# A change to a kernel

A Trainium2 kernel in raw Bass. Each change is traced through the code before it is run; then its result is given, and at the end why.

## The inputs

From the reference program:

~~~python
D_MODEL = 2048
BATCH = 1
SEQ = 512
DEPTH = 1
DEC_BATCH = 8
DEC_SEQ = 8
PAST_LEN = 4096
PAGE_SIZE = 128
MIX_WIDTH = D_MODEL
GLA_WIDTH = 3 * MIX_WIDTH // 8
ML_WIDTH = 3 * MIX_WIDTH // 8
S5_WIDTH = MIX_WIDTH - GLA_WIDTH - ML_WIDTH
GLA_HEADS = 6
GLA_DV = GLA_WIDTH // GLA_HEADS
GLA_DK = GLA_DV // 2
GLA_RANK = 16
GLA_TAU = 16.0
GLA_CHUNK = 16
ML_HEADS = 6
ML_DH = ML_WIDTH // ML_HEADS
ML_CHUNK = 64
S5_CH = 16
S5_GROUPS = S5_WIDTH // S5_CH
S5_P = 64
PEER_HEADS = 8
PEER_DQ = 256
N_KEYS = 128
N_EXPERTS = N_KEYS * N_KEYS
PEER_TOPK = 16
PEER_BLOCK = 64
NORM_EPS = 1e-6
IN_SPLITS = (GLA_HEADS * GLA_DK, GLA_HEADS * GLA_DK, GLA_WIDTH, GLA_WIDTH, GLA_RANK,
             ML_WIDTH, ML_WIDTH, ML_WIDTH, ML_WIDTH, ML_HEADS, ML_HEADS, S5_WIDTH)
IN_COLS = 2 * GLA_HEADS * GLA_DK + 2 * GLA_WIDTH + GLA_RANK + 4 * ML_WIDTH + 2 * ML_HEADS + S5_WIDTH
kernel_name = 'hymba_gla_mlstm_s5_peer_adaln_step'
~~~

The reference program's inputs, by name, type and shape:

~~~text
x_prompt: float32 [1, 512, 2048]
x_sample: float32 [8, 8, 2048]
state_gla: float32 [1, 8, 6, 64, 128]
state_mlstm_c: float32 [1, 8, 6, 128, 128]
state_mlstm_n: float32 [1, 8, 6, 128]
state_mlstm_m: float32 [1, 8, 6]
state_s5_re: float32 [1, 8, 32, 64]
state_s5_im: float32 [1, 8, 32, 64]
c_prompt: float32 [1, 2048]
c_sample: float32 [8, 2048]
w_ada: float32 [1, 2048, 12288]
b_ada: float32 [1, 12288]
norm_gain: float32 [1, 2, 2048]
w_in: float32 [1, 2048, 5916]
gla_w_gate_up: float32 [1, 16, 384]
gla_b_gate: float32 [1, 384]
gla_norm_gain: float32 [1, 768]
ml_b_igate: float32 [1, 6]
ml_b_fgate: float32 [1, 6]
ml_norm_gain: float32 [1, 768]
s5_lambda_re: float32 [1, 32, 64]
s5_lambda_im: float32 [1, 32, 64]
s5_log_dt: float32 [1, 32]
s5_b_re: float32 [1, 32, 64, 16]
s5_b_im: float32 [1, 32, 64, 16]
s5_c_re: float32 [1, 32, 16, 64]
s5_c_im: float32 [1, 32, 16, 64]
s5_d: float32 [1, 32, 16]
s5_w_glu: float32 [1, 512, 512]
s5_b_glu: float32 [1, 512]
s5_norm_gain: float32 [1, 512]
w_out: float32 [1, 2048, 2048]
peer_w_q: float32 [1, 2048, 2048]
peer_sub_keys: float32 [1, 8, 2, 128, 128]
peer_u: float32 [1, 16384, 2048]
peer_v: float32 [1, 16384, 2048]
final_gain: float32 [2048]
~~~

## The kernel

This version passes the check below. Parts that the changes do not touch are left out, as marked.

~~~python
from contextlib import ExitStack
import numpy as np
import concourse.bass as bass
from concourse import mybir
ALU = mybir.AluOpType
ACT = mybir.ActivationFunctionType
AX = mybir.AxisListType
F32 = mybir.dt.float32
F32R = mybir.dt.float32r
U32 = mybir.dt.uint32
I32 = mybir.dt.int32
P = 128
D = 2048
KC = D // P
NSEQ, SLEN = 8, 8
TP, TS = 512, NSEQ * SLEN
T = TP + TS
HALF = T // 2
NT = 5
# ... lines 20 to 26 left out
PH, NK, TOPK = 8, 128, 16
TBLK = 32
TD = 384
RND = 8
# ... lines 31 to 33 left out
WT = 256
NCOND = 1 + NSEQ
Z_GG, Z_MO, Z_SU, Z_GQ, Z_GK, Z_MQ, Z_MK, Z_N = 0, 6, 12, 16, 19, 22, 28, 34
V_NG1, V_NG2, V_FG, V_BADA, V_GG, V_MG, V_SG, V_BGLU, V_SD, V_BG, V_LRE, V_LIM, V_LDT, V_N = (
# ... lines 38 to 42 left out
class Chain:
    def __init__(self, eng, sem):
        self.eng, self.sem, self.n, self.loop = eng, sem, 0, None
# ... lines 46 to 51 left out
    def enter(self, i, per):
        self.loop, self.start, self.per = i * per, self.n, per
    def leave(self, count):
        assert self.n - self.start == self.per, (self.n - self.start, self.per)
        self.n, self.loop = self.start + self.per * count, None
def build(nc, a, o):
    ctx = ExitStack()
    with ctx:
        def sb(name, cols, dt=F32, rows=P):
            return ctx.enter_context(nc.sbuf_tensor(name, [rows, cols], dt))
        def sem(name):
            return ctx.enter_context(nc.semaphore(name))
        ident, ones, iota = sb("ident", P), sb("ones", P), sb("iota", P)
        vec = sb("vec", V_N)
        modT = sb("modT", 96 * NCOND)
# ... lines 67 to 76 left out
        rstd = sb("rstd", T)
        gate_tmp = sb("gate_tmp", TS)[:, :]
        attw = sb("attw", 4 * P + 2 * TS)
        ada_rows = sb("ada_rows", 2 * WT)
        silu32, fold9 = sb("silu32", KC * 32), sb("fold9", 16)
        AR = 46720
        arena_at = nc.sbuf_base
        arena = sb("arena", AR)
        def rounded(name, off, n):
            assert off + n <= AR
            return nc.alloc_sbuf_tensor_at(name, [P, n], F32R, offset=arena_at + 4 * off)
        def at(off, n, rows=P):
            assert off + n <= AR
            return arena[0:rows, off:off + n]
        HT, RING, ZF = 0, KC * T, KC * T + 2 * KC * WT
        MV = ZF + Z_N * T
        SM = MV + NT * 768
        GV = SM + 3 * T
        MO = ZF + Z_MO * T
# ... lines 96 to 101 stand in the diff
        sq = at(GV, 2 * T).rearrange("p (b t) -> p b t", t=T)
        gvT, mvT = (at(x, NT * 768).rearrange("p (n c) -> p n c", c=768) for x in (GV, MV))
        wsmall = at(GV + 2 * T, KC * 70).rearrange("p (c n) -> p c n", n=70)
        rows = at(SM, 3 * T).rearrange("p (r t) -> p r t", t=T)
        mixT = zF[:, 0:KC, :]
# ... lines 107 to 116 left out
        g_wgu = rstd[0:16, 0:384]
# ... lines 118 to 140 left out
        n_rs = at(2 * T, 2 * T).rearrange("p (b t) -> p b t", t=T)
# ... lines 142 to 149 left out
        assert LATE + 10752 <= SM
# ... lines 151 to 157 left out
        s_rhosm = at(MO + 2952, 72)
        s_gl = zF[:, Z_SU:Z_SU + 4, :]
# ... lines 160 to 166 stand in the diff
        U0 = 2 * KC * T
        blk_raw = [at(U0 + 2 * D * s, D) for s in range(3)]
        blk_lo = [rounded(f"blk_lo{s}", U0 + 2 * D * s, D) for s in range(3)]
        blk_hi = [rounded(f"blk_hi{s}", U0 + 2 * D * s + D, D) for s in range(3)]
# ... lines 171 to 174 left out
        p_sc = at(C0, NT * 2 * PH * NK).rearrange("p (n c k) -> p n c k", n=NT, k=NK)
        R1 = C0 + NT * 2 * PH * NK
        p_keys = at(R1, 2 * PH * NK).rearrange("p (c n) -> p c n", n=NK)
# ... lines 178 to 213 left out
        xfin = at(10240, KC * T).rearrange("p (c t) -> p c t", t=T)
        sqf = at(26624, 2 * T).rearrange("p (b t) -> p b t", t=T)
        smp = at(28160, 4 * TS).rearrange("p (c b t) -> p c b t", c=4, t=SLEN)
        PS = ctx.enter_context(nc.psum_tensor("PS", [P, 4096], F32))
        def bank(n, lo=0, cols=512, rows_=P, base=0):
            return PS[base:base + rows_, 512 * n + lo:512 * n + lo + cols]
        def tail(pair):
            return bank(5, 192, TS) if pair == 1 else bank(1, TS * pair, TS)
        def flat(pair, cols=T):
            return PS[:, 1024 * pair:1024 * pair + cols]
        def split(pair):
            return PS[:, 1024 * pair:1024 * pair + 1024].rearrange("p (b t) -> p b t", b=2)[:, :, 0:HALF]
        def halves(ap):
            return ap.rearrange("p (b t) -> p b t", b=2)
        def seqs(ap):
            return ap.rearrange("p (b t) -> p b t", t=SLEN)
        gd = nc.dram_tensor("gate_scratch", (P, TD // TBLK, NK, TBLK), F32, kind="Internal").ap()
        ad = nc.dram_tensor("activation_scratch", (P, NK, T), F32, kind="Internal").ap()
        xd = nc.dram_tensor("x_scratch", (P, KC, T), F32, kind="Internal").ap()
        act_table = ad.rearrange("p i (t o) -> (p i t) o", o=1)
        v_table = a["peer_v"].rearrange("i p d -> (i p) d")
        cond_in, x_in, small_in = sem("cond_in"), sem("x_in"), sem("small_in")
        ring_in = [sem(f"ring{s}_in") for s in range(2)]
# ... lines 237 to 242 left out
        ada_made, ada_out, ada_turned = sem("ada_made"), sem("ada_out"), sem("ada_turned")
        prod_made, prod_out = sem("prod_made"), sem("prod_out")
# ... lines 245 to 251 stand in the diff
                                                               sem("gla_sm"), sem("gla_att"), sem("gla_attw"))
        gla_oout, gla_kvs, gla_states = sem("gla_oout"), sem("gla_kvs"), sem("gla_states")
# ... lines 254 to 262 left out
        hn_gate, hn_sq, hn_sum, hn_ms, hn_root, hn_out = (sem("hn_gate"), sem("hn_sq"), sem("hn_sum"), sem("hn_ms"),
                                                          sem("hn_root"), sem("hn_out"))
# ... lines 265 to 268 left out
        gla_oatt, s5_ldt = sem("gla_oatt"), sem("s5_ldt")
        s5_bu, s5_buout, s5_h, s5_y, s5_yout = (sem("s5_bu"), sem("s5_buout"), sem("s5_h"), sem("s5_y"),
# ... lines 271 to 278 stand in the diff
        oh_made, g_made, g_out = sem("oh_made"), sem("g_made"), sem("g_out")
        g_saved = [sem(f"stage{k}_saved") for k in range(2)]
# ... lines 281 to 287 left out
                                                                   sem("co_hi_made"), sem("co_lo_made"))
        ev_made, vp_made, acc_made = sem("ev_made"), sem("vp_made"), sem("acc_made")
# ... lines 290 to 296 stand in the diff
        A_END = [16 * (1 + len([n for n in range(NQ, NB_ALL) if n % 3 == k])) for k in range(3)]
        def co_step(n):
# ... lines 299 to 305 left out
        TILES = ([("f", n) for n in F_TILES[0:5]] + [("v", n) for n in V_TILES[0:3]] + [("f", n) for n in F_TILES[5:14]]
# ... lines 307 to 311 left out
        Y_Z, Y_ADA, Y_OUT, Y_END = 16, 16 + len(TILES), 48 + len(TILES), 56 + len(TILES)
        def ring_fills(y):
            return 16 * (y // 2 + 1)
# ... lines 315 to 323 left out
        def _(sp):
# ... lines 325 to 332 left out
            def load(y):
# ... lines 334 to 344 left out
                sp.dma_start(ring[y % 2], w.rearrange("p (c n) -> p c n", c=KC)).then_inc(ring_in[y % 2], 16)
            sp.dma_start(siluc[:, :], a["cT"]).then_inc(cond_in, 16)
            sp.dma_start(vec[:, :], a["vecs"]).then_inc(small_in, 16)
            sp.dma_start(gbias[:, :], a["gate_bias"]).then_inc(small_in, 16)
            sp.dma_start(m0[:, :], a["m0"]).then_inc(small_in, 16)
            sp.dma_start(xT, a["xT"]).then_inc(x_in, 16)
# ... lines 351 to 353 left out
            for lo, n, dst in ((0, 16, 0), (16, 6, 32), (22, 6, 64)):
                sp.dma_start(wsmall[:, :, dst:dst + n],
# ... lines 356 to 359 left out
            for k in range(2):
                for g in range(2):
                    sp.dma_start(s_B[64 * g:64 * g + 64, k, :, 16 * g:16 * g + 16], a["s5_b"][k, g]).then_inc(s5_in, 16)
# ... lines 363 to 369 stand in the diff
                if h >= 2:
                    sp.wait_ge(ml_stored[h % 2], 64 * (h // 2))
                cs = m_Cs[:, h % 2]
                sp.dma_start(cs[:, :, 0:P], a["state_c"][:, h].rearrange("b k v -> k b v")).then_inc(ml_state_in[h % 2], 16)
                sp.dma_start(cs[:, :, P], a["state_n"][h], allow_slow_non_contiguous=True).then_inc(ml_state_in[h % 2], 16)
            def store_ml(h):
                sp.wait_ge(ml_head, h + 1)
                cs = m_Cs[:, h % 2]
                sp.dma_start(o["c_p"][h], m_C[:, 3, 0:P]).then_inc(ml_stored[h % 2], 16)
                sp.dma_start(o["n_p"][:, h:h + 1], m_C[:, 3, P:P + 1], allow_slow_non_contiguous=True).then_inc(ml_stored[h % 2], 16)
                sp.dma_start(o["c_s"][:, h].rearrange("b k v -> k b v"), cs[:, :, 0:P]).then_inc(ml_stored[h % 2], 16)
                sp.dma_start(o["n_s"][h], cs[:, :, P], allow_slow_non_contiguous=True).then_inc(ml_stored[h % 2], 16)
# ... lines 382 to 394 left out
            load(Y_OUT)
            load(Y_OUT + 1)
            for k in range(2):
                sp.wait_ge(ml_stored[k], 64 * HEADS // 2)
            sp.wait_ge(m_stored, 32)
# ... lines 400 to 413 stand in the diff
                load_block(a["w_q"][n], n, n)
            for n in range(3, NQ + 2):
                sp.wait_ge(blk_made, n - 2)
                load_block(a["w_q"][n] if n < NQ else a["peer_ut"][n - NQ], n, n % 3)
            with sp.Fori(0, (NB_ALL - NQ - 2) // 3) as i:
# ... lines 419 to 443 left out
            for k in range(3, UNITS):
                load_value(k)
                for q in range(2, NK // 4):
# ... lines 447 to 453 stand in the diff
            sp.wait_ge(y_out, 64)
        @block.gpsimd
        def _(pool):
# ... lines 457 to 459 left out
            pool.affine_select(out=ident[:, :], in_=ident[:, :], compare_op=ALU.not_equal, fill=1.0, base=0,
# ... lines 461 to 463 left out
            step(pool.tensor_tensor(fold9[:, 0:NCOND], ident[:, 0:NCOND], ident[:, 32:32 + NCOND], ALU.add))
            step(pool.tensor_tensor(fold9[:, 0:NCOND], fold9[:, 0:NCOND], ident[:, 64:64 + NCOND], ALU.add))
            step(pool.tensor_tensor(fold9[:, 0:NCOND], fold9[:, 0:NCOND], ident[:, 96:96 + NCOND], ALU.add))
            pool.iota(iota[:, :], [[1, P]], base=0, channel_multiplier=0,
# ... lines 468 to 507 left out
            for p in range(3):
                if p:
                    pool.wait_ge(gla_stored, 32 * p)
                pool.dma_start(g_S0, a["state_gla"].rearrange("b (p q) v -> p q b v", q=P)[p]).then_inc(gla_state_in, 16)
                pool.wait_ge(gla_states, p + 1)
                pool.dma_start(o["gla_p"].rearrange("(p q) v -> p q v", q=P)[p], g_S[:, 0, :]).then_inc(gla_stored, 16)
                pool.dma_start(o["gla_s"].rearrange("b (p q) v -> p q b v", q=P)[p], g_S0).then_inc(gla_stored, 16)
            pool.wait_ge(gla_stored, 96)
            pool.wait_ge(s5_stored, 32)
            for h in range(HEADS):
                cs = m_Cs[:, h % 2]
# ... lines 519 to 522 left out
                pool.tensor_copy(m_nbs, cs[:, :, P:P + 1].broadcast_to([P, NSEQ, P])).then_inc(ml_spread, 1)
                pool.wait_ge(ml_kw, h + 1)
                pool.tensor_tensor(m_kwm, m_kw[0:TS, 4:5, :].broadcast_to([TS, NSEQ, P]),
                                   segm[:, :].unsqueeze(2).broadcast_to([TS, NSEQ, P]), ALU.mult).then_inc(ml_spread, 1)
# ... lines 527 to 532 left out
            def act_column(k, s):
                dst, idx = ((act3, aidx3), (act4, aidx4))[k]
# ... lines 535 to 556 left out
        def _(act):
            step = Chain(act, act_step)
            def square_chunks(src, dst, n0):
                for c in range(KC):
# ... lines 561 to 566 stand in the diff
                        act.wait_ge(ada_made, i * 2 + (s + 1))
                        act.wait_ge(ada_turned, i * 2 + (s + 1))
                        act.activation(ada_rows[:, WT * s:WT * s + WT], bank(2 * s + 1, 0, WT),
                                       ACT.Copy).then_inc(ada_out, 1)
            def ada_tile_out(u):
                act.wait_ge(ada_made, 16 + u + 1)
                act.wait_ge(ada_turned, 16 + u + 1)
                act.activation(ada_rows[:, WT * (u % 2):WT * (u % 2) + WT], bank(3, 0, WT),
                               ACT.Copy).then_inc(ada_out, 1)
            def root(n0):
                act.wait_ge(ms_made, n0 + 1)
                act.activation(rstd[:, :], rstd[:, :], ACT.Sqrt).then_inc(root_made, 1)
# ... lines 579 to 582 left out
            act.activation(silu32[:, :].rearrange("p (c n) -> p c n", n=32)[:, :, 0:NCOND],
                           siluc[:, :].rearrange("p (c n) -> p c n", n=NCOND), ACT.Silu).then_inc(silu_made, 1)
            act.wait_ge(x_in, 16)
# ... lines 586 to 589 left out
            act.wait_ge(small_in, 48)
            act.activation(s_par[:, 0], vec[:, V_LDT:V_LDT + 16], ACT.Exp).then_inc(s5_ldt, 1)
# ... lines 592 to 597 left out
            act.activation(rows[0:16, 0], PS[0:16, 3072:3072 + T], ACT.Copy).then_inc(small_out, 1)
# ... lines 599 to 602 left out
            def s5_turned():
                for k in range(2):
                    act.wait_ge(s5_bt, k + 1)
                    act.activation(s_BT[:, k].rearrange("p q c -> p (q c)"), bank(2 + k), ACT.Copy).then_inc(s5_ready, 1)
# ... lines 607 to 621 left out
            def gla_keys():
                for n in range(NT):
                    nr = P if n < 4 else TS
                    act.wait_ge(gla_tr, n + 1)
                    act.activation(g_kd[0:nr, n, :], bank(2 + n, 0, 384, nr), ACT.Copy).then_inc(gla_ktok, 1)
            def gla_values(p):
                act.wait_ge(gla_oatt, NT * (p + 1))
                for hh, zc in ((0, Z_GQ), (1, Z_GK)):
                    step(act.activation(zF[:, zc + p, 0:TP], bank(4 + hh), ACT.Copy))
                    act.activation(zF[:, zc + p, TP:T], bank(2 + hh, 256, TS), ACT.Copy).then_inc(gla_oout, 1)
            def ml_logs():
                act.wait_ge(gla_stored, 96)
# ... lines 634 to 645 left out
            def job_out(job, u):
# ... lines 647 to 649 left out
                if kind == "f":
                    act.activation(zF[:, 2 * n + j // 2, HALF * (j % 2):HALF * (j % 2) + HALF], bank(job % 2, 0, HALF),
                                   ACT.Copy).then_inc(z_out, 1)
                else:
                    nr = P if j < 4 else TS
                    lo = WT * (n % 3)
                    act.activation((gvT if n < 3 else mvT)[0:nr, j, lo:lo + WT], bank(job % 2, 0, WT, nr),
                                   ACT.Copy).then_inc(z_out, 1)
            for u in range(len(TILES)):
                for job in range(FIRST[u], FIRST[u + 1]):
                    if job == FIRST[11]:
                        act.wait_ge(s5_yout, 20)
                    if job == FIRST[17] - 2:
                        act.wait_ge(gla_stored, 96)
# ... lines 664 to 680 left out
            for h in range(HEADS):
                act.wait_ge(ml_bc, h + 1)
                act.activation(m_E[:, 0:TP], bank(2), ACT.Copy)
                act.activation(m_E[:, TP:T], tail(1), ACT.Copy).then_inc(ml_floor, 1)
# ... lines 685 to 690 left out
            act.activation(zF[:, Z_GG:Z_GG + 6], zF[:, Z_GG:Z_GG + 6], ACT.Silu).then_inc(hn_gate, 1)
            act.activation(zF[:, Z_MO:Z_MO + 6], zF[:, Z_MO:Z_MO + 6], ACT.Sigmoid).then_inc(hn_gate, 1)
# ... lines 693 to 696 left out
            for c in range(12 + 1):
# ... lines 698 to 701 left out
                if c >= 1:
                    act.wait_ge(hn_ms, c)
                    act.activation(n_rs[:, (c - 1) % 2], n_rs[:, (c - 1) % 2], ACT.Sqrt).then_inc(hn_root, 1)
                    if c <= 8:
                        ada_tile_out(24 + c - 1)
            act.wait_ge(s5_yout, 20)
            act.activation(s_gl, s_gl, ACT.Gelu_apprx_tanh).then_inc(s5_gelu, 1)
# ... lines 709 to 718 stand in the diff
            act.wait_ge(norm_made, 2)
            act.activation(h_hi[:, :], h2T[:, :], ACT.Copy).then_inc(h_hi_made, 1)
            def high(n, k, fills):
                act.wait_ge(blk_in[k], fills)
                act.activation(blk_hi[k][:, :], blk_raw[k], ACT.Copy).then_inc(blk_hi_made, 1)
            def query_out(n, k):
                act.wait_ge(blk_made, n + 1)
                act.wait_ge(sc_made, n + 1)
                act.activation(p_qT[:, k, T:T + TS], split(k)[:, 1, HALF - TS:HALF], ACT.Copy)
                act.activation(halves(p_qT[:, k, 0:T]), split(k), ACT.Copy).then_inc(blk_out, 1)
            def gelu_out(n, k, uses):
                act.wait_ge(blk_made, n + 1)
                act.wait_ge(a_saved[k], uses)
                act.activation(halves(actv[:, k]), split(k), ACT.Gelu_apprx_tanh).then_inc(blk_out, 1)
# ... lines 733 to 754 left out
            for n in range(NQ + 1, GB + 1):
# ... lines 756 to 761 left out
                if at_ == 0 and 0 <= t < 3:
                    act.wait_ge(sel_tr, t + 1)
                    act.activation(p_selT[:, :, P * t:P * t + P], bank(6, 0, 384).rearrange("p (r t) -> p r t", r=3),
                                   ACT.Copy).then_inc(sel_out, 1)
            with act.Fori(0, GL) as w:
                for u in range(16):
# ... lines 768 to 771 left out
                    act.activation(stage[k][:, :, 4 * (u % 8):4 * (u % 8) + 4].rearrange("p i t -> p t i"),
                                   bank(6 + u % 2).rearrange("p (t i) -> p t i", i=P), ACT.Copy).then_inc(g_out, 1)
# ... lines 774 to 792 left out
            def value_high(k):
# ... lines 794 to 796 left out
                act.activation(ev_hi[k % HIS][:, :], ev_raw[k % RAWS], ACT.Copy).then_inc(ev_hi_made, 1)
# ... lines 798 to 817 left out
            for c in range(KC):
                act.wait_ge(fin_made, c // 4 + 1)
                if c >= 2:
                    act.wait_ge(sq_used, 2 * KC + c - 1)
                act.activation(sqf[:, c % 2], xfin[:, c], ACT.Square).then_inc(sq_made, 1)
            root(2)
        @block.vector
        def _(dve):
            step = Chain(dve, dve_step)
            tt, ts, stt = dve.tensor_tensor, dve.tensor_scalar, dve.scalar_tensor_tensor
            mod = modT[:, :].rearrange("p (c n) -> p c n", n=NCOND)
            sc9 = scaleg[:, :].rearrange("p (c n) -> p c n", n=NCOND)
            def modulation(c0, n, at_, turns):
                dve.wait_ge(ada_turned, turns + 2)
                return tt(mod[:, c0:c0 + n], at_.rearrange("p (c n) -> p c n", n=NCOND),
                          vec[:, V_BADA + c0:V_BADA + c0 + n].unsqueeze(2).broadcast_to([P, n, NCOND]), ALU.add)
            def modulation_late(g):
                return modulation(32 + 16 * g, 16, bank(3, WT, 16 * NCOND), 16 + 8 * (g + 1))
            def inverse_root(n0, pair):
                dve.wait_ge(sq_used, KC * (n0 + 1))
                ts(rstd[:, :], flat(pair), 1.0 / D, EPS, ALU.mult, ALU.add).then_inc(ms_made, 1)
                dve.wait_ge(root_made, n0 + 1)
                step(dve.reciprocal(rstd[:, :], rstd[:, :]))
            def modulated(hT, src, gain, shift, scale):
                step(stt(sc9, mod[:, scale:scale + KC], 1.0,
                         vec[:, gain:gain + KC].unsqueeze(2).broadcast_to([P, KC, NCOND]), ALU.add, ALU.mult))
                step(tt(hT, src, rstd[:, :].unsqueeze(1).broadcast_to([P, KC, T]), ALU.mult))
                for c in range(KC):
                    ins = ts(hT[:, c, 0:TP], hT[:, c, 0:TP], sc9[:, c, 0:1], mod[:, shift + c, 0:1], ALU.mult, ALU.add)
                step(ins)
                hs = hT[:, :, TP:T].rearrange("p c (b t) -> p c b t", t=SLEN)
# ... lines 849 to 854 stand in the diff
            dve.wait_ge(small_in, 48)
            inverse_root(0, 3)
            ins = modulation(0, 32, bank(4, 0, 288), 16)
            step(ins)
            modulated(hT, xT, V_NG1, 0, 16).then_inc(norm_made, 1)
            dve.wait_ge(norm_made, 1)
            par = [s_par[:, k] for k in range(16)]
            lre, lim = vec[:, V_LRE:V_LRE + 16], vec[:, V_LIM:V_LIM + 16]
# ... lines 863 to 866 left out
            step(ts(par[11], par[11], ROUNDER, None, ALU.subtract))
            step(stt(par[12], par[11], -TWO_PI_HI, par[2], ALU.mult, ALU.add))
            step(stt(par[12], par[11], -TWO_PI_LO, par[12], ALU.mult, ALU.add))
# ... lines 870 to 926 left out
            for i in range(20):
# ... lines 928 to 979 left out
                if sample:
                    step(dve.tensor_copy(s_hn[:, 0, 4 * q:4 * q + 4, :], s_h[:, 0, :, SLEN - 1:TS:SLEN]))
                    dve.tensor_copy(s_hn[:, 1, 4 * q:4 * q + 4, :], s_h[:, 1, :, SLEN - 1:TS:SLEN]).then_inc(s5_h, 1)
# ... lines 983 to 1019 left out
            for p in range(3):
                dve.wait_ge(gla_kv, p + 1)
                if p:
                    dve.wait_ge(gla_oatt, NT * p)
                    dve.wait_ge(gla_stored, 32 * p)
# ... lines 1025 to 1030 left out
                dve.wait_ge(gla_state_in, 16 * (p + 1))
                tt(g_S0m, g_S0, g_sc[:, 0, p, 16:24].unsqueeze(2).broadcast_to([P, NSEQ, P]), ALU.mult)
                dve.wait_ge(gla_ktok, NT)
                tt(g_kdm, g_kd[0:TS, 4:5, P * p:P * p + P].broadcast_to([TS, NSEQ, P]),
                   segm[:, :].unsqueeze(2).broadcast_to([TS, NSEQ, P]), ALU.mult).then_inc(gla_sm, 1)
# ... lines 1036 to 1047 left out
                tt(g_S0, g_S0, PS[:, 3072:4096].rearrange("p (n c) -> p n c", c=P), ALU.add).then_inc(gla_states, 1)
# ... lines 1049 to 1079 left out
            cols = bank(0, 0, 60).rearrange("p (k n h) -> p k n h", k=2, h=H6)
# ... lines 1081 to 1084 left out
            for h in range(HEADS):
                cs = m_Cs[:, h % 2]
# ... lines 1087 to 1119 left out
                stt(m_E[:, 0:TP], bank(2), -1.0, m_E[:, 0:TP], ALU.mult, ALU.max)
                step(stt(m_E[:, TP:T], tail(1), -1.0, m_E[:, TP:T], ALU.mult, ALU.max))
# ... lines 1122 to 1126 left out
                for b in range(NSEQ):
                    ins = stt(cs[:, b], cs[:, b], m_dec[:, h, 4 + b:5 + b], bank((4, 6, 7)[b // 3], 129 * (b % 3), 129),
# ... lines 1129 to 1131 left out
            dve.wait_ge(hn_gate, 2)
            def head_out(c):
                dve.wait_ge(hn_root, c + 1)
                step(dve.reciprocal(n_rs[:, c % 2], n_rs[:, c % 2]))
                step(stt(n_rs[:, c % 2], raw_head(c), vec[:, V_GG + c:V_GG + c + 1], n_rs[:, c % 2], ALU.mult, ALU.mult))
                ins = tt(zF[:, c], n_rs[:, c % 2], zF[:, c], ALU.mult)
                ins.then_inc(hn_out, 1)
                dve.wait_ge(hn_out, c + 1)
            for c in range(12):
                dve.wait_ge(hn_sum, c + 1)
                ts(n_rs[:, c % 2], flat(2 * (c % 2)), 1.0 / P, EPS, ALU.mult, ALU.add).then_inc(hn_ms, 1)
# ... lines 1143 to 1147 left out
            for m in range(4):
                dve.wait_ge(s5_sig, m + 1)
# ... lines 1150 to 1156 stand in the diff
            step(dve.reciprocal(rstd[:, :], rstd[:, :]))
            for m in range(4):
                ins = stt(zF[:, Z_SU + m], s_sg[:, m], vec[:, V_SG + m:V_SG + m + 1], rstd[:, :], ALU.mult, ALU.mult)
# ... lines 1160 to 1180 stand in the diff
            dve.wait_ge(h_hi_made, 1)
            tt(h_lo[:, :], h2T[:, :], h_hi[:, :].bitcast(F32), ALU.subtract).then_inc(h_lo_made, 1)
            def low(n, k):
                dve.wait_ge(blk_hi_made, n + 1)
                tt(blk_lo[k][:, :], blk_raw[k], blk_hi[k][:, :].bitcast(F32), ALU.subtract).then_inc(blk_lo_made, 1)
            def score_out(c):
                dve.wait_ge(sc_made, c + 4)
                cs = slice(c, c + 1) if isinstance(c, int) else bass.ds(c, 1)
                dve.tensor_copy(p_sc[:, 0:4, cs, :].rearrange("p n c k -> p n (c k)"),
                                bank(6).rearrange("p (n k) -> p n k", k=NK)).then_inc(sc_out, 1)
                dve.tensor_copy(p_sc[:, 4, cs, :].rearrange("p c k -> p (c k)"), bank(7, 0, NK)).then_inc(sc_out, 1)
            low(0, 0)
            low(1, 1)
            with dve.Fori(0, NQ // 3) as i:
# ... lines 1195 to 1204 left out
            dve.wait_ge(sc_out, 4 * PH + 2)
# ... lines 1206 to 1209 left out
            for n in range(NT):
# ... lines 1211 to 1225 left out
                tt(p_tv, p_tv, mx.unsqueeze(2).broadcast_to([P, PH, TOPK]), ALU.subtract).then_inc(soft_in, 1)
# ... lines 1227 to 1302 left out
            def coefficient_low(n):
                dve.wait_ge(co_hi_made, n + 1)
                tt(co_lo[n % COS][:, :], ag_acts[n // 4 % 2][:, TD * (n % 4):TD * (n % 4) + TD],
                   co_hi[n % COS][:, :].bitcast(F32), ALU.subtract).then_inc(co_lo_made, 1)
            def add_half(m):
                for c in range(RND):
# ... lines 1309 to 1312 left out
                    dst, src = acc[:, RND * (m % 2) + c], bank((c + 6) % 8, 0, TD)
                    ins = dve.tensor_copy(dst, src) if m < 2 else tt(dst, dst, src, ALU.add)
                    ins.then_inc(acc_made, 1)
            def add_rows(s):
# ... lines 1317 to 1321 left out
                dst = acc_rows[1] if s < 64 else acc_rows[0]
# ... lines 1323 to 1336 left out
            for k in range(2, UNITS):
                value_low(k)
                for q in range(2, NK // 4):
                    if co_step(4 * q) - 2 == k:
                        coefficients(q)
                for n in range(3, NK):
                    if co_step(n) == k:
                        coefficient_low(n)
                if k % RND == 2 and k > RND:
                    add_half(k // RND - 1)
# ... lines 1347 to 1353 stand in the diff
            dve.wait_ge(acc_made, 2 * NK)
            for q in range(4):
                if q >= 2:
                    for c in range(4 * q, 4 * q + 4):
                        stt(xfin[:, c, 0:TD], acc[:, c], mod[:, 80 + c, 0:1], xfin[:, c, 0:TD], ALU.mult, ALU.add)
                dve.wait_ge(sp_turned, 4 * q + 4)
                ps = PS[:, 1024 * (q % 3):1024 * (q % 3) + 1024].rearrange("p (c t) -> p c t", c=4)
                step(tt(smp, ps[:, :, P:P + TS].rearrange("p c (b t) -> p c b t", t=SLEN),
                        mod[:, 80 + 4 * q:84 + 4 * q, 1:NCOND].unsqueeze(3).broadcast_to([P, 4, NSEQ, SLEN]), ALU.mult))
                for j in range(4):
                    c = 4 * q + j
                    stt(xfin[:, c, TD:TP], ps[:, j, 0:P], mod[:, 80 + c, 0:1], xfin[:, c, TD:TP], ALU.mult, ALU.add)
                tt(xfin[:, 4 * q:4 * q + 4, TP:T], xfin[:, 4 * q:4 * q + 4, TP:T],
                   smp.rearrange("p c b t -> p c (b t)"), ALU.add).then_inc(fin_made, 1)
                dve.wait_ge(fin_made, q + 1)
            inverse_root(2, 3)
            for c in range(KC):
                ins = stt(xfin[:, c], xfin[:, c], vec[:, V_FG + c:V_FG + c + 1], rstd[:, :], ALU.mult, ALU.mult)
                if c % 4 == 3:
                    ins.then_inc(y_made, 1)
        @block.tensor
        def _(pe):
# ... lines 1376 to 1395 left out
            def ada_tile(u):
# ... lines 1397 to 1401 left out
                if u < 32:
                    y = Y_ADA + u
                    pe.wait_ge(ring_in[y % 2], ring_fills(y))
# ... lines 1405 to 1409 left out
            with pe.Fori(0, 8) as i:
                for s in range(2):
                    pe.wait_ge(ring_in[s], i * 16 + 16)
# ... lines 1413 to 1431 left out
            def s5_inputs(i):
# ... lines 1433 to 1436 left out
                for k in range(2):
                    for j in range(4):
                        r = slice(32 * j, 32 * j + 32)
                        ins = mm(bank(2 + j, P * k, w), s_BT[r, k, q], zF[r, Z_SU + q, lo:lo + w],
                                 start=True, stop=True)
                ins.then_inc(s5_bu, 1)
            def s5_outputs(i):
# ... lines 1444 to 1448 left out
                for j in range(4):
                    for k in range(2):
                        ins = mm(bank(6 + i % 2, 0, w, 32, 32 * j), s_CT[:, k, 4 * q + j, :], s_hs[i % 2][:, k, j, 0:w],
# ... lines 1452 to 1458 stand in the diff
                    for lo, w in ((0, TP), (TP, TS)):
                        ins = mm(flat(p + 1)[:, lo:lo + w], g_wgu[:, P * p:P * p + P], rows[0:16, 0, lo:lo + w],
# ... lines 1461 to 1551 left out
            for u in range(len(TILES)):
# ... lines 1553 to 1555 left out
                pe.wait_ge(ring_in[y % 2], ring_fills(y))
# ... lines 1557 to 1636 left out
            for c in range(12):
# ... lines 1638 to 1640 left out
                for lo, w in ((0, TP), (TP, TS)):
                    ins = mm(flat(2 * (c % 2))[:, lo:lo + w], ones[:, :], n_sq[:, c % 2, lo:lo + w], start=True, stop=True)
# ... lines 1643 to 1648 left out
            for m in range(4):
                for lo, w in ((0, TP), (TP, TS)):
                    for c in range(4):
                        ins = mm(flat(m)[:, lo:lo + w], s_wg[:, c, P * m:P * m + P], s_gl[:, c, lo:lo + w],
                                 start=c == 0, stop=c == 3)
                ins.then_inc(s5_glu, 1)
            pe.wait_ge(s5_sig, 5)
            for lo, w in ((0, TP), (TP, TS)):
# ... lines 1657 to 1679 stand in the diff
                hi = blk_hi[k][:, :].rearrange("p (c n) -> p c n", n=P)
                lo = blk_lo[k][:, :].rearrange("p (c n) -> p c n", n=P)
                for x in range(2):
                    cols = slice(HALF * x, HALF * x + HALF)
                    for c in range(KC):
                        mm(split(k)[:, x], hi[:, c], h_part[0][:, c, cols], start=c == 0, stop=False)
                        mm(split(k)[:, x], hi[:, c], h_part[1][:, c, cols], start=False, stop=False)
                        ins = mm(split(k)[:, x], lo[:, c], h_part[0][:, c, cols], start=False, stop=c == KC - 1)
# ... lines 1688 to 1691 left out
            def scores(c, k):
                pe.wait_ge(blk_out, c + 4)
                pe.wait_ge(sc_out, c * 2 + 2)
# ... lines 1695 to 1698 left out
                ins.then_inc(sc_made, 1)
            def turn_selection(n):
                pe.wait_ge(sel_made, n + 1)
                pe.wait_ge(sc_out, 4 * PH + 2)
# ... lines 1703 to 1758 left out
            def turn_rows(c):
                slot = c % 12
                if c >= 12:
                    pe.wait_ge(fin_made, 1)
# ... lines 1763 to 1766 left out
            pe.wait_ge(acc_made, 2 * NK)
# ... lines 1768 to 1790 left out
    ins = {
        "cT": chunks(c.T).reshape(P, -1),
        "xT": chunks(x.T),
        "vecs": vecs(g["norm_gain"][0], g["norm_gain"][1], g["final_gain"], g["b_ada"], g["gla_norm_gain"],
                     g["ml_norm_gain"], g["s5_norm_gain"], g["s5_b_glu"], g["s5_d"], g["gla_b_gate"],
                     g["s5_lambda_re"], g["s5_lambda_im"], np.repeat(g["s5_log_dt"], S5P)),
# ... lines 1797 to 1838 left out
~~~

## The check

Each version is built for the chip and then run in the instruction-level simulator with its race detector on. The run must end, and the outputs must be finite and agree with the reference within bounds. A version can fail by a data race, a semaphore race, a deadlock, NaN or inf, wrong values, a read of memory that it has not written, or a refusal by the build. The simulator fills memory that was never written with NaN and refuses most reads of bytes that still belong to an earlier tile.

## Change 1, to the kernel above

~~~diff
--- before.py
+++ after.py
@@ -96,6 +96,7 @@
         LATE = ZF + Z_MQ * T
         LAST = ZF + (Z_N - 1) * T
         hT = at(HT, KC * T).rearrange("p (c t) -> p c t", t=T)
+        ring_flat = [at(RING + s * KC * WT, KC * WT) for s in range(2)]
         ring = [at(RING + s * KC * WT, KC * WT).rearrange("p (c n) -> p c n", c=KC) for s in range(2)]
         zF = at(ZF, Z_N * T).rearrange("p (c t) -> p c t", t=T)
         xT = at(ZF, KC * T).rearrange("p (c t) -> p c t", t=T)
@@ -160,7 +161,13 @@
         s_wg = at(ZF + (Z_GQ + 4) * T, 4 * 512).rearrange("p (c n) -> p c n", c=4)
         s_sg = at(ZF + (Z_GQ + 8) * T, 4 * T).rearrange("p (c t) -> p c t", t=T)
         xres = at(ZF + KC * T, KC * T).rearrange("p (c t) -> p c t", t=T)
-        sq2 = at(ZF, 2 * T).rearrange("p (b t) -> p b t", t=T)
+        sq2 = at(ZF + 32 * T, 2 * T).rearrange("p (b t) -> p b t", t=T)
+        mix_hi, mix_lo = rounded("mix_hi", HT, KC * T), rounded("mix_lo", ZF, KC * T)
+        mix_raw = nc.alloc_sbuf_tensor_at("mix_raw", [P, KC * T], F32, offset=arena_at + 4 * ZF)[:, :].rearrange(
+            "p (c t) -> p c t", t=T)
+        mix_part = [t[:, :].rearrange("p (c t) -> p c t", t=T) for t in (mix_hi, mix_lo)]
+        out_hi = [rounded(f"out_hi{s}", x, KC * WT) for s, x in enumerate((ZF + 32 * T, SM + 2 * T))]
+        out_lo = [rounded(f"out_lo{s}", RING + s * KC * WT, KC * WT) for s in range(2)]
         h2T = nc.alloc_sbuf_tensor_at("h2T", [P, KC * T], F32, offset=arena_at)
         h_hi, h_lo = rounded("h_hi", KC * T, KC * T), rounded("h_lo", 0, KC * T)
         h_part = [t[:, :].rearrange("p (c t) -> p c t", t=T) for t in (h_hi, h_lo)]
@@ -245,7 +252,7 @@
         wsmall_clear, wsmall_in, small_made, small_out = (sem("wsmall_clear"), sem("wsmall_in"), sem("small_made"),
                                                           sem("small_out"))
         z_made, z_out = sem("z_made"), sem("z_out")
-        gla_w_in, gla_state_in, gla_stored = sem("gla_w_in"), sem("gla_state_in"), sem("gla_stored")
+        gla_state_in, gla_stored = sem("gla_state_in"), sem("gla_stored")
         gla_lin, gla_ln, gla_dist, gla_exp, gla_kdec = (sem("gla_lin"), sem("gla_ln"), sem("gla_dist"),
                                                         sem("gla_exp"), sem("gla_kdec"))
         gla_tr, gla_ktok, gla_kv, gla_sm, gla_att, gla_attw = (sem("gla_tr"), sem("gla_ktok"), sem("gla_kv"),
@@ -271,8 +278,10 @@
                                                 sem("s5_yout"))
         s5_gelu, s5_glu, s5_sig, s5_mix, s5_stored = (sem("s5_gelu"), sem("s5_glu"), sem("s5_sig"), sem("s5_mix"),
                                                       sem("s5_stored"))
-        x_again, res_made, x_saved = sem("x_again"), sem("res_made"), sem("x_saved")
-        keys_in, sc_made, sc_out = sem("keys_in"), sem("sc_made"), sem("sc_out")
+        res_made, x_saved = sem("res_made"), sem("x_saved")
+        mix_hi_made, mix_lo_made, out_hi_made, out_lo_made = (sem("mix_hi_made"), sem("mix_lo_made"),
+                                                              sem("out_hi_made"), sem("out_lo_made"))
+        sc_made, sc_out = sem("sc_made"), sem("sc_out")
         h_hi_made, h_lo_made = sem("h_hi_made"), sem("h_lo_made")
         soft_in, soft_out = sem("soft_in"), sem("soft_out")
         sel_made, sel_tr, sel_out = sem("sel_made"), sem("sel_tr"), sem("sel_out")
@@ -290,7 +299,7 @@
         cols_made, idx_made, act_in = sem("cols_made"), sem("idx_made"), [sem(f"act{k}_in") for k in range(2)]
         rows_in = [sem(f"rows{k}_in") for k in range(ROWS)]
         rows_used, sp_turned = sem("rows_used"), sem("sp_turned")
-        x_back, fin_made, y_made, y_out = sem("x_back"), sem("fin_made"), sem("y_made"), sem("y_out")
+        fin_made, y_made, y_out = sem("fin_made"), sem("y_made"), sem("y_out")
         NQ, NB_ALL = KC, KC + NK
         TB = 9
         GB, GL = NQ + 2 + TB * NT, TD // (2 * TBLK)
@@ -363,7 +372,7 @@
                     sp.dma_start(s_CT[64 * g:64 * g + 64, k, :, 16 * g:16 * g + 16], a["s5_c"][k, g]).then_inc(s5_in, 16)
             sp.wait_ge(norm_made, 1)
             sp.dma_start(s_h0, a["s5_h0"]).then_inc(s5_in, 16)
-            sp.dma_start(g_wgu, a["w_gate_up"]).then_inc(gla_w_in, 16)
+            sp.dma_start(g_wgu, a["w_gate_up"]).then_inc(small_in, 16)
             for y in range(Y_Z + 2, Y_ADA + 2):
                 load(y)
             def load_ml(h):
@@ -400,14 +409,14 @@
             sp.wait_ge(hn_out, 12)
             sp.dma_start(s_wg, a["w_glu"].rearrange("p (c n) -> p c n", c=4)).then_inc(s5_in, 16)
             sp.wait_ge(s5_mix, 3)
-            sp.dma_start(xres, a["xT"]).then_inc(x_again, 16)
+            sp.dma_start(xres, a["xT"]).then_inc(x_in, 16)
             for y in range(Y_OUT + 2, Y_END):
                 load(y)
             sp.wait_ge(res_made, KC)
             sp.dma_start(xd, xres).then_inc(x_saved, 16)
             sp.wait_ge(x_saved, 16)
             sp.wait_ge(norm_made, 2)
-            sp.dma_start(p_keys, a["keysT"].rearrange("p (c n) -> p c n", n=NK)).then_inc(keys_in, 16)
+            sp.dma_start(p_keys, a["keysT"].rearrange("p (c n) -> p c n", n=NK)).then_inc(small_in, 16)
             def load_block(src, n, k):
                 sp.dma_start(blk_raw[k], src).then_inc(blk_in[k], 16)
             for n in range(3):
@@ -447,7 +456,7 @@
                     if co_step(4 * q - 5) + 4 == k:
                         load_factors(q)
             sp.wait_ge(rows_used, NSP)
-            sp.dma_start(xfin, xd).then_inc(x_back, 16)
+            sp.dma_start(xfin, xd).then_inc(x_in, 16)
             for q in range(4):
                 sp.wait_ge(y_made, q + 1)
                 sp.dma_start(o["yT"][:, 4 * q:4 * q + 4], xfin[:, 4 * q:4 * q + 4]).then_inc(y_out, 16)
@@ -561,6 +570,9 @@
                     if c >= 2:
                         act.wait_ge(sq_used, n0 * KC + c - 1)
                     act.activation(dst[:, c % 2], src[:, c], ACT.Square).then_inc(sq_made, 1)
+            def mix_high(cs):
+                for c in cs:
+                    act.activation(mix_part[0][:, c], mix_raw[:, c], ACT.Copy).then_inc(mix_hi_made, 1)
             def ada_first_out():
                 with act.Fori(0, 8) as i:
                     for s in range(2):
@@ -709,10 +721,25 @@
             for m in range(4):
                 act.wait_ge(s5_glu, m + 1)
                 act.activation(s_sg[:, m], flat(m), ACT.Sigmoid, bias=vec[:, V_BGLU + m:V_BGLU + m + 1]).then_inc(s5_sig, 1)
+                act.wait_ge(hn_out, 3 * m + 3)
+                mix_high(range(3 * m, 3 * m + 3))
             act.wait_ge(s5_mix, 1)
             act.activation(s_gl, s_sg, ACT.Square).then_inc(s5_sig, 1)
             act.wait_ge(s5_mix, 2)
             act.activation(rstd[:, :], rstd[:, :], ACT.Sqrt).then_inc(s5_sig, 1)
+            def out_high(t):
+                act.wait_ge(ring_in[(Y_OUT + t) % 2], ring_fills(Y_OUT + t))
+                if t >= 2:
+                    act.wait_ge(prod_made, 2 * (t - 2) + 2)
+                for q in range(4):
+                    cols = slice(1024 * q, 1024 * q + 1024)
+                    act.activation(out_hi[t % 2][:, cols], ring_flat[t % 2][:, cols], ACT.Copy).then_inc(out_hi_made, 1)
+            out_high(0)
+            out_high(1)
+            act.wait_ge(s5_mix, 3)
+            mix_high(range(12, 16))
+            for t in range(2, 8):
+                out_high(t)
             act.wait_ge(res_made, KC)
             square_chunks(xres, sq2, 1)
             root(1)
@@ -849,6 +876,16 @@
                 wide = [P, KC, NSEQ, SLEN]
                 step(tt(hs, hs, sc9[:, :, 1:NCOND].unsqueeze(3).broadcast_to(wide), ALU.mult))
                 return tt(hs, hs, mod[:, shift:shift + KC, 1:NCOND].unsqueeze(3).broadcast_to(wide), ALU.add)
+            def mix_low(cs, n):
+                for k, c in enumerate(cs):
+                    dve.wait_ge(mix_hi_made, n + k + 1)
+                    tt(mix_part[1][:, c], mix_raw[:, c], mix_part[0][:, c].bitcast(F32), ALU.subtract).then_inc(mix_lo_made, 1)
+            def out_low(t):
+                for q in range(4):
+                    dve.wait_ge(out_hi_made, 4 * t + q + 1)
+                    cols = slice(1024 * q, 1024 * q + 1024)
+                    tt(out_lo[t % 2][:, cols], ring_flat[t % 2][:, cols], out_hi[t % 2][:, cols].bitcast(F32),
+                       ALU.subtract).then_inc(out_lo_made, 1)
             for places, n in ((prod_out, 4), (sc_out, 2)):
                 dve.sem_inc(places, n)
             dve.wait_ge(x_in, 16)
@@ -1150,7 +1187,9 @@
                 ins = tt(s_sg[:, m], s_sg[:, m], s_gl[:, m], ALU.mult)
                 if m < 3:
                     step(ins)
+                    mix_low(range(3 * m, 3 * m + 3), 3 * m)
             ins.then_inc(s5_mix, 1)
+            mix_low(range(9, 12), 9)
             dve.wait_ge(s5_sum, 1)
             ts(rstd[:, :], flat(0), 1.0 / 512, EPS, ALU.mult, ALU.add).then_inc(s5_mix, 1)
             dve.wait_ge(s5_sig, 6)
@@ -1160,21 +1199,26 @@
                 if m < 3:
                     step(ins)
             ins.then_inc(s5_mix, 1)
-            dve.wait_ge(x_again, 16)
-            def residual(i, base, m, dst, chunk, gate_chunk):
-                xc = dst[:, bass.ds(chunk, 1), :].rearrange("p c t -> p (c t)")
-                gcol = modT[:, bass.ds((chunk + gate_chunk) * NCOND, NCOND)]
-                dve.wait_ge(prod_made, chunk + (base + 1))
-                step(tt(seqs(gate_tmp), seqs(flat(m)[:, TP:T]), gcol[:, 1:NCOND].unsqueeze(2).broadcast_to([P, NSEQ, SLEN]),
+            out_low(0)
+            mix_low(range(12, 16), 12)
+            out_low(1)
+            dve.wait_ge(x_in, 32)
+            def residual(chunk):
+                m = chunk % 2
+                xc, gcol = xres[:, chunk], mod[:, 32 + chunk]
+                pair = PS[:, 1024 * m:1024 * m + 1024].rearrange("p (b t) -> p b t", b=2)
+                dve.wait_ge(prod_made, chunk + 1)
+                step(tt(seqs(gate_tmp), seqs(pair[:, 1, 256:T - 256]), gcol[:, 1:NCOND].unsqueeze(2).broadcast_to([P, NSEQ, SLEN]),
                         ALU.mult))
-                stt(xc[:, 0:TP], flat(m)[:, 0:TP], gcol[:, 0:1], xc[:, 0:TP], ALU.mult, ALU.add).then_inc(prod_out, 1)
+                stt(halves(xc[:, 0:TP]), pair[:, :, 0:256], gcol[:, 0:1], halves(xc[:, 0:TP]), ALU.mult, ALU.add
+                    ).then_inc(prod_out, 1)
                 tt(xc[:, TP:T], xc[:, TP:T], gate_tmp, ALU.add).then_inc(res_made, 1)
                 dve.wait_ge(res_made, chunk + 1)
-            with dve.Fori(0, 8) as i:
-                step.enter(i, 2)
-                for m in range(2):
-                    residual(i, 0, m, xres, i * 2 + m, 32)
-            step.leave(8)
+            for t in range(8):
+                residual(2 * t)
+                residual(2 * t + 1)
+                if t < 6:
+                    out_low(t + 2)
             dve.wait_ge(prod_out, 16 + 4)
             inverse_root(1, 3)
             modulated(h2T[:, :].rearrange("p (c t) -> p c t", t=T), xres, V_NG2, 48, 64).then_inc(norm_made, 1)
@@ -1347,7 +1391,7 @@
                 while placed < NSP and rows_step(placed) == k:
                     add_rows(placed)
                     placed += 1
-            dve.wait_ge(x_back, 16)
+            dve.wait_ge(x_in, 48)
             for c in range(RND):
                 stt(xfin[:, c, 0:TD], acc[:, c], mod[:, 80 + c, 0:1], xfin[:, c, 0:TD], ALU.mult, ALU.add)
             add_half(2 * NK // RND - 1)
@@ -1452,7 +1496,7 @@
                                  start=k == 0, stop=k == 1)
                 ins.then_inc(s5_y, 1)
             def gla_gates():
-                pe.wait_ge(gla_w_in, 16)
+                pe.wait_ge(small_in, 64)
                 pe.wait_ge(masks_made, 1)
                 pe.wait_ge(s5_yout, 20)
                 for p in range(3):
@@ -1657,23 +1701,26 @@
                 for c in range(4):
                     ins = mm(flat(0)[:, lo:lo + w], ones[:, :], s_gl[:, c, lo:lo + w], start=c == 0, stop=c == 3)
             ins.then_inc(s5_sum, 1)
-            pe.wait_ge(s5_mix, 3)
-            pe.wait_ge(hn_out, 12)
+            pe.wait_ge(mix_lo_made, 16)
             with pe.Fori(0, 4) as i:
                 for x in range(2):
                     y = Y_OUT + x
-                    pe.wait_ge(ring_in[y % 2], i * 16 + ring_fills(y))
+                    pe.wait_ge(out_lo_made, i * 8 + (4 * x + 4))
+                    hi, lo = (t[x][:, :].rearrange("p (c n) -> p c n", c=KC) for t in (out_hi, out_lo))
                     for m in range(2):
                         pe.wait_ge(prod_out, i * 4 + (2 * x + m + 3))
-                        for lo, w in ((0, TP), (TP, TS)):
+                        for b in range(2):
+                            out, cols = bank(2 * m + b, 0, (256, T - 256)[b]), slice(256 * b, (256, T)[b])
                             for c in range(KC):
-                                ins = mm(flat(m)[:, lo:lo + w], ring[y % 2][:, c, P * m:P * m + P], mixT[:, c, lo:lo + w],
-                                         start=c == 0, stop=c == KC - 1)
+                                wc = slice(P * m, P * m + P)
+                                mm(out, hi[:, c, wc], mix_part[0][:, c, cols], start=c == 0, stop=False)
+                                mm(out, hi[:, c, wc], mix_part[1][:, c, cols], start=False, stop=False)
+                                ins = mm(out, lo[:, c, wc], mix_part[0][:, c, cols], start=False, stop=c == KC - 1)
                         ins.then_inc(prod_made, 1)
             sum_squares(sq2, 1, 3)
             pe.wait_ge(h_hi_made, 1)
             pe.wait_ge(h_lo_made, 1)
-            pe.wait_ge(keys_in, 16)
+            pe.wait_ge(small_in, 80)
             def block_product(n, k, between=None):
                 pe.wait_ge(blk_lo_made, n + 1)
                 pe.wait_ge(blk_out, n + 1)
~~~

### Trace

1. Hunks in order.
 - `ring_flat` gives flat views of the two ring slots.
 - `sq2` moves to ZF+32T. New names are `mix_hi` (HT), `mix_lo` and `mix_raw` (ZF), `out_hi` (ZF+32T and SM+2T) and `out_lo` (RING + s*KC*WT).
 - `gla_w_in` and `keys_in` fold into `small_in` (64, 80). `x_again` and `x_back` fold into `x_in` (32, 48).
 - Four new semaphores: `mix_hi_made`, `mix_lo_made`, `out_hi_made`, `out_lo_made`.
 - ACT gains `mix_high` and `out_high`. DVE gains `mix_low`, `out_low` and an unrolled `residual`.
 - PE's output product becomes three products per chunk in banks 0-3, and waits on `mix_lo_made` and `out_lo_made`.

2. Addresses in words: T=576, RING=9216, ZF=17408, MV=36992, SM=40832, GV=42560.
 - `mix_hi` is 0..9216 and ends where the ring starts.
 - `mix_lo` is 17408..26624, exactly chunks 0..15 of `zF`. `xres` follows at 26624..35840.
 - `out_hi[0]` is 35840..39936, over z chunks 32, 33 and part of MV. `out_hi[1]` is 41984..46080, under 46720.
 - `sq2` at 35840..36992 lies in `out_hi[0]`. Its writer waits `res_made` KC, after the last product, so PE has finished with those bytes.

3. Does `mix_high` for m=0 overwrite `n_rs` (2T..4T) while DVE still uses it? ACT waits only `hn_out` 3. It also waits `s5_glu` 1, whose product reads `s_wg`, and that load is issued after `sp.wait_ge(hn_out, 12)`. The PE wait for `s_wg` is in left-out lines. That product already read `s_wg` in the passing kernel, so the ordering carries over.

4. In-place low parts: `mix_low` reads `mix_raw[c]` and writes the same bytes as `mix_lo[c]`, element by element, after `mix_hi_made` c+1.
 - Counts: m=0,1,2 take chunks 0..8, then 9..11, then 12..15 with n=12. The total is 16, matching `mix_lo_made` 16.
 - Chunks 12..15 are final at `s5_mix` 3, which ACT waits before `mix_high(range(12, 16))`. PE's read of `s_gl` for the sum precedes `s5_sum`, which DVE waits.

5. Could ACT and DVE wait on each other?
 - ACT does sigmoid m, then high 3m..3m+2. DVE needs `s5_sig` m+1 and then those highs.
 - ACT's `s5_mix` 1 wait comes after high 11, and DVE raises it before `mix_low(range(9, 12), 9)`.
 - `out_high(0)` and `out_high(1)` need only ring fills. `out_high(2)` needs `prod_made` 2, which PE gives after tile 0.
 - No cycle appears.

6. Merged semaphores.
 - `small_in` reaches 48 from three loads. The fourth is issued after `norm_made` 1, which follows DVE's `small_in` 48, so the first 48 can only be those three. PE's 64 then needs the fourth. The keys load waits `norm_made` 2, long after PE passed 64, and gives 80.
 - `x_in` 16, 32, 48: the second load waits `s5_mix` 3 and the third waits `rows_used`, each after the earlier fill was consumed.

7. PSUM in the new product.
 - m=0 uses banks 0 and 1, m=1 banks 2 and 3, with widths 256 and 320 of 512. Each bank starts a single group with `start=c == 0`.
 - `residual` reads `pair[:, :, 0:256]` for tokens 0..511 and `pair[:, 1, 256:320]` for 512..575, which matches.
 - `prod_out` wait for i=0, x=0, m=0 is 3 against a start of 4. At x=1, m=0 it is 5, so residual 0 has freed banks 0 and 1. The wait comes before `tt(xc[:, TP:T]...)`, but the gate read of the pair sits in a `step` ahead of the `prod_out` increment.

8. Ring slots. The load writes `ring[y % 2]` and increments `ring_in[y % 2]`. `out_high(t)` waits `ring_in[(Y_OUT + t) % 2]` but reads `ring_flat[t % 2]`. These agree only if Y_OUT is even. What is its parity?
 - `Y_OUT = 48 + len(TILES)`. Job kinds are "f" and a value kind. An "f" tile n fills chunks 2n and 2n+1 of `zF`, and Z_N=34 gives 17 tiles. The values are `gvT` and `mvT`, 768 columns each in tiles of 256 (`lo = WT * (n % 3)`), which gives 6.
 - The printed start of the list takes 5 + 3 + 9 = 17 tiles. The rest is in left-out lines, but 3 "f" and 3 value tiles remain, total 23.
 - Cross-check of the 48: modulation has 96 chunks, or 48 tiles, 16 first and 32 late, so no padding tile is counted there.
 - So Y_OUT = 71, which is odd. The old PE line `ring[y % 2]` with `y = Y_OUT + x` was right for either parity.

9. First trips with Y_OUT=71.
 - `load(71)` fills slot 1 and raises `ring_in[1]` to 16*36 = 576. `load(72)` fills slot 0 and raises `ring_in[0]` to 16*37 = 592.
 - `out_high(0)` waits `ring_in[1]` ≥ 576, then reads slot 0. The DMA writing slot 0 signals only `ring_in[0]`, which ACT has not waited for at 592.
 - DVE's `out_low(0)` then rewrites slot 0, itself waiting only `out_hi_made`.
 - `out_high(1)` waits `ring_in[0]` and reads slot 1, which happens to be covered by the earlier wait.

10. Middle trip. y=73 goes to slot 1. Its load guard is left out; to be sound for the old kernel it need wait only for tile 0's products (`prod_made` 2). Slot 1 now holds `out_lo[1]`, still to be read by PE for tile 1. `out_high(2)` waits `ring_in[1]` for y=73 and reads slot 0, which still holds tile 0's low residue or a partial y=74. The last trip, t=7, is mismatched the same way.

11. Values: even with fortunate timing, t=0 multiplies weight tile 1 and adds it to `xres` chunks 0 and 1, so the residual would be wrong. That is finite damage and shows only in the final comparison.

12. Operand legality: ACT Copy SBUF to SBUF with an F32R output, DVE subtract writing F32R, and F32R matmul operands have the form already used for `blk_hi` and `blk_lo`. Nothing new is illegal.

13. Ranking: the access of ring slot 0 by `out_high(0)`, which waits only `ring_in[1]`, is met first. The slot 1 overwrite and the wrong tile order follow. The forecast is a data race. The one assumption is that the unseen tail of `TILES` completes 23 entries.

Verdict before the run: it fails with a data race (chance of passing: 12 in 100).

### Result

The version read memory that it had not written, or went out of bounds.

~~~text
RuntimeError: Attempt to read data for sbuf tensor mix_raw_51 (id: 32) accessed memory that's potentially conflicting with
  - arena (line 61, 
~~~

## Trying a fix

The message, cut inside its first entry, refuses a read through `mix_raw_51` because its bytes still belong to `arena`. `mix_raw` is a separate tensor from `alloc_sbuf_tensor_at` at ZF, but `head_out` writes those chunks through `zF`, a view of `arena`; `mix_high` is the first to read them by the new name. The change's `mix_raw` definition set this off. The repair can read through `arena`: `mixT` covers the same 16 chunks, as `blk_raw` does for blocks. Apart from the ring slots, no other printed read has this slip. Behind it stands the slot mismatch of steps 8 to 10: 5888 wide projection columns over 256 give 23 tiles, so Y_OUT is likely 71 and tile 0 lands in slot 1. Raw reads, `out_lo` writes and PE's `out_lo` reads must therefore follow `(Y_OUT + t) % 2`.

~~~diff
--- before.py
+++ after.py
@@ -164,6 +164,5 @@
         sq2 = at(ZF + 32 * T, 2 * T).rearrange("p (b t) -> p b t", t=T)
         mix_hi, mix_lo = rounded("mix_hi", HT, KC * T), rounded("mix_lo", ZF, KC * T)
-        mix_raw = nc.alloc_sbuf_tensor_at("mix_raw", [P, KC * T], F32, offset=arena_at + 4 * ZF)[:, :].rearrange(
-            "p (c t) -> p c t", t=T)
+        mix_raw = mixT
         mix_part = [t[:, :].rearrange("p (c t) -> p c t", t=T) for t in (mix_hi, mix_lo)]
         out_hi = [rounded(f"out_hi{s}", x, KC * WT) for s, x in enumerate((ZF + 32 * T, SM + 2 * T))]
@@ -734,5 +733,6 @@
                 for q in range(4):
                     cols = slice(1024 * q, 1024 * q + 1024)
-                    act.activation(out_hi[t % 2][:, cols], ring_flat[t % 2][:, cols], ACT.Copy).then_inc(out_hi_made, 1)
+                    act.activation(out_hi[t % 2][:, cols], ring_flat[(Y_OUT + t) % 2][:, cols],
+                                   ACT.Copy).then_inc(out_hi_made, 1)
             out_high(0)
             out_high(1)
@@ -885,5 +885,6 @@
                     dve.wait_ge(out_hi_made, 4 * t + q + 1)
                     cols = slice(1024 * q, 1024 * q + 1024)
-                    tt(out_lo[t % 2][:, cols], ring_flat[t % 2][:, cols], out_hi[t % 2][:, cols].bitcast(F32),
+                    slot = (Y_OUT + t) % 2
+                    tt(out_lo[slot][:, cols], ring_flat[slot][:, cols], out_hi[t % 2][:, cols].bitcast(F32),
                        ALU.subtract).then_inc(out_lo_made, 1)
             for places, n in ((prod_out, 4), (sc_out, 2)):
@@ -1707,5 +1708,5 @@
                     y = Y_OUT + x
                     pe.wait_ge(out_lo_made, i * 8 + (4 * x + 4))
-                    hi, lo = (t[x][:, :].rearrange("p (c n) -> p c n", c=KC) for t in (out_hi, out_lo))
+                    hi, lo = (t[:, :].rearrange("p (c n) -> p c n", c=KC) for t in (out_hi[x], out_lo[y % 2]))
                     for m in range(2):
                         pe.wait_ge(prod_out, i * 4 + (2 * x + m + 3))
~~~

`mixT` names the tensor that wrote the bytes, so the read is allowed, and `mix_lo` then replaces each chunk in place as `blk_lo` does. The ring slots now agree with the fill semaphores for either parity, and no count or address total changes. What remains is the left-out load guard, which should wait for the products of the tile two before, and the lifetimes of the bytes under `out_hi` and `mix_hi`. These are likely sound, so a pass is more likely than not. Chance of passing: 83 in 100.

The patched version was refused by the build.

~~~text
DOES NOT COMPILE: (TensorTensor: I-6752)Source Kernel "kernel:"File "kernel.py",line 882 [INTERNAL_ERROR] [NCC_IBIR228] State buffer allocation failed: total size of tensors that need to be allocated in state buffer to execute I-6752 exceeds state buffer per-partition capacity.
Total accessed bytes per partition: 260616
Tensor details:
arena: 186880 Bytes per Partition and total of: 23920640 Bytes in SB
mix_hi_49: 36864 Bytes per Partition and total of: 4718592 Bytes in SB
mix_lo_50: 36864 Bytes per Partition and total of: 4718592 Bytes in SB
SB partition size: 229376
[cut]
~~~

### A second try, on top of the first

The build refused the patched version before it ran, so the first cause is not contradicted, but its patch fell short. The message names line 882, the subtract in `mix_low`. The build counts every tensor an instruction touches at its full size: `arena` 186880, `mix_hi_49` 36864 and `mix_lo_50` 36864 are 260608 of the 260616 bytes reported, against 229376. With `mix_raw` read through `arena`, that operand brought in all of `arena`. Reading through `arena` has to stay, since `zF` wrote the bytes, so the named tensors must shrink. One `mix_lo` tensor per chunk is 2304 bytes and gives 226048, the same as `modulated` with `h2T`, `arena` and `rstd`. Halves would give 242176, still too much. `mix_high` needs 223744 and `out_low` 219648, so both fit as they are.

~~~diff
--- before.py
+++ after.py
@@ -163,7 +163,7 @@
         xres = at(ZF + KC * T, KC * T).rearrange("p (c t) -> p c t", t=T)
         sq2 = at(ZF + 32 * T, 2 * T).rearrange("p (b t) -> p b t", t=T)
-        mix_hi, mix_lo = rounded("mix_hi", HT, KC * T), rounded("mix_lo", ZF, KC * T)
+        mix_hi, mix_lo = rounded("mix_hi", HT, KC * T), [rounded(f"mix_lo{c}", ZF + c * T, T) for c in range(KC)]
         mix_raw = mixT
-        mix_part = [t[:, :].rearrange("p (c t) -> p c t", t=T) for t in (mix_hi, mix_lo)]
+        mix_part = [mix_hi[:, :].rearrange("p (c t) -> p c t", t=T), [t[:, :] for t in mix_lo]]
         out_hi = [rounded(f"out_hi{s}", x, KC * WT) for s, x in enumerate((ZF + 32 * T, SM + 2 * T))]
         out_lo = [rounded(f"out_lo{s}", RING + s * KC * WT, KC * WT) for s in range(2)]
@@ -880,5 +880,5 @@
                 for k, c in enumerate(cs):
                     dve.wait_ge(mix_hi_made, n + k + 1)
-                    tt(mix_part[1][:, c], mix_raw[:, c], mix_part[0][:, c].bitcast(F32), ALU.subtract).then_inc(mix_lo_made, 1)
+                    tt(mix_part[1][c], mix_raw[:, c], mix_part[0][:, c].bitcast(F32), ALU.subtract).then_inc(mix_lo_made, 1)
             def out_low(t):
                 for q in range(4):
@@ -1716,5 +1716,5 @@
                                 wc = slice(P * m, P * m + P)
                                 mm(out, hi[:, c, wc], mix_part[0][:, c, cols], start=c == 0, stop=False)
-                                mm(out, hi[:, c, wc], mix_part[1][:, c, cols], start=False, stop=False)
+                                mm(out, hi[:, c, wc], mix_part[1][c][:, cols], start=False, stop=False)
                                 ins = mm(out, lo[:, c, wc], mix_part[0][:, c, cols], start=False, stop=c == KC - 1)
                         ins.then_inc(prod_made, 1)
~~~

`mix_low` now touches 226048 bytes of named tensors plus the 8 that the message counts besides, which leaves over 3000 under 229376. The sixteen tensors cover the same bytes as before, in the same order, so waits and values do not change, and PE reads each chunk by the name that wrote it. The run itself has not yet been seen past the build: a fault in lifetimes, or in the left-out guard of `load`, could still show. A pass is likelier. Chance of passing: 83 in 100.

The patched version passed the check.

The pass confirms that the names now agree and the instruction fits; the patched version was not run on a chip. The naming hunks leave bytes and waits as they were; only the slot hunks change data, for `Y_OUT` likely 71, and no run tested them alone. Nothing is given up. "Reading through `arena` has to stay" is false: the two final writes could go through `mix_raw`. "`head_out` writes those chunks" holds for 0 to 11; `stt(zF[:, Z_SU + m], ...)` writes 12 to 15.

## Why change 1 failed

The deciding rule, that bytes are read under the name that last wrote them, comes from the check's text and the first message. Before the change PE read `mixT`, itself a `zF` view, so the product read the chunks through `arena`, the name that had written them.

The naming hunks cure no data error. Addresses, values and waits stay the same, with `hn_out` and `s5_mix` 3 as completion semaphores, so for this fault only the checker objects. No run on a chip is shown.

The build adds a second rule: the tensors one instruction touches, each at full size, must together fit a partition. A small separate name would pass it more easily than a view of `arena`, which always brings in the whole arena.

The slot fault has its own rule. `ring_in[s]` counts the fills of slot `s` alone, so here it has to be paired with slot `s`. The old product kept this by using `y % 2` both in the wait and in `ring[y % 2]`.

The trace in hindsight. Step 4 missed the fault. It said "`mix_low` reads `mix_raw[c]`" and followed counts and in-place order, which are right, but never asked which name had written those bytes. Step 12 compared the operands with `blk_hi`, yet `blk_raw` is made by `at(...)` and so belongs to `arena`, unlike `mix_raw`. Setting the `alloc_sbuf_tensor_at("mix_raw", ...)` line beside `tt(zF[:, c], ...)` would have shown the mismatch.

Step 13's ranking is false: each ACT `mix_high` for chunks 0 to 11 comes before `out_high(0)`, so the slot 0 access is not met first. The forecast of a data race named the wrong kind of failure.

The slot fault of steps 8 to 11 stands on 48 + 23 = 71, where the 23 rests partly on left-out lines. The first run stopped before it and no run showed it. The patched version does not have it for either parity: it indexes the ring and `out_lo` by `(Y_OUT + t) % 2` or `y % 2`.

To carry over. When a change adds a second named tensor over bytes that an older view fills, check that each read uses the name of the last write, even where the addresses and semaphores are right, and add up the full sizes of the tensors that each instruction then touches.
